# A change to a kernel

A Trainium2 kernel in raw Bass. Each change is traced through the code before it is run; then its result is given, and at the end why.

## The inputs

From the reference program:

~~~python
D_MODEL = 1024
BATCH = 1
SEQ = 256
DEPTH = 2
PLE_DIM = 256
EPS = 1e-6
N_ATTN_HEADS = 8
N_BUCKETS = 32
MAX_DISTANCE = 128
SC_WIDTH = D_MODEL // 2
CONV_WIDTH = 3
SWA_HEADS = N_ATTN_HEADS
SWA_KV_HEADS = 2
SWA_HEAD_DIM = (D_MODEL // 2) // SWA_HEADS
SWA_WINDOW = 128
SWA_BLOCK = 128
SWA_Q_WIDTH = SWA_HEADS * SWA_HEAD_DIM
SWA_KV_WIDTH = SWA_KV_HEADS * SWA_HEAD_DIM
D_IN_EVEN = 3 * SC_WIDTH + SWA_Q_WIDTH + 2 * SWA_KV_WIDTH
MOBA_HEADS = N_ATTN_HEADS
MOBA_HEAD_DIM = D_MODEL // MOBA_HEADS
MOBA_BLOCK = 256
MOBA_TOPK = 3
MOBA_Q_CHUNK = 32
D_FF = ((8 * D_MODEL // 3 + 127) // 128) * 128
N_EXPERTS = 8
TOP_K = 2
D_FF_EXPERT = 7 * D_MODEL // 2
N_EVEN = (DEPTH + 1) // 2
N_ODD = DEPTH // 2
kernel_name = "hybrid_conv_swa_moba_moe_trunk"
_drawn_inputs = setup_inputs
def setup_inputs(seed: int = 0) -> dict:
    key = jax.random.key(seed)
    ks = iter(jax.random.split(key, 40))
    f32 = jnp.float32
    def dense(shape, fan_in):
        return jax.random.normal(next(ks), shape, f32) * (fan_in ** -0.5)
    def gain(shape):
        return 1.0 + 0.05 * jax.random.normal(next(ks), shape, f32)
    return {
        "x": jax.random.normal(next(ks), (BATCH, SEQ, D_MODEL), f32),
        "p": jax.random.normal(next(ks), (DEPTH, BATCH, SEQ, PLE_DIM), f32),
        "rel_bias": 0.5 * jax.random.normal(next(ks), (N_BUCKETS, N_ATTN_HEADS), f32),
        "final_norm": gain((D_MODEL,)),
        "e_norm_mix": gain((N_EVEN, D_MODEL)),
        "e_w_in": dense((N_EVEN, D_MODEL, D_IN_EVEN), D_MODEL),
        "e_conv_w": dense((N_EVEN, CONV_WIDTH, SC_WIDTH), CONV_WIDTH),
        "e_sinks": 0.5 * jax.random.normal(next(ks), (N_EVEN, SWA_HEADS), f32),
        "e_w_out": dense((N_EVEN, SC_WIDTH + SWA_Q_WIDTH, D_MODEL), SC_WIDTH + SWA_Q_WIDTH),
        "e_norm_ffn": gain((N_EVEN, D_MODEL)),
        "e_ffn_gate": dense((N_EVEN, D_MODEL, D_FF), D_MODEL),
        "e_ffn_up": dense((N_EVEN, D_MODEL, D_FF), D_MODEL),
        "e_ffn_down": dense((N_EVEN, D_FF, D_MODEL), D_FF),
        "e_norm_ple": gain((N_EVEN, D_MODEL)),
        "e_ple_gate": dense((N_EVEN, D_MODEL, D_MODEL), D_MODEL),
        "e_ple_proj": dense((N_EVEN, PLE_DIM, D_MODEL), PLE_DIM),
        "o_norm_mix": gain((N_ODD, D_MODEL)),
        "o_w_qkv": dense((N_ODD, D_MODEL, 3 * D_MODEL), D_MODEL),
        "o_w_o": dense((N_ODD, D_MODEL, D_MODEL), D_MODEL),
        "o_norm_ffn": gain((N_ODD, D_MODEL)),
        "o_router": dense((N_ODD, D_MODEL, N_EXPERTS), D_MODEL),
        "o_exp_gate": dense((N_ODD, N_EXPERTS, D_MODEL, D_FF_EXPERT), D_MODEL),
        "o_exp_up": dense((N_ODD, N_EXPERTS, D_MODEL, D_FF_EXPERT), D_MODEL),
        "o_exp_down": dense((N_ODD, N_EXPERTS, D_FF_EXPERT, D_MODEL), D_FF_EXPERT),
        "o_norm_ple": gain((N_ODD, D_MODEL)),
        "o_ple_gate": dense((N_ODD, D_MODEL, D_MODEL), D_MODEL),
        "o_ple_proj": dense((N_ODD, PLE_DIM, D_MODEL), PLE_DIM),
    }
def setup_inputs(seed=0):
    import zlib
    import numpy as np
    out = dict(_drawn_inputs(seed))
    spreads = {}
    factors = {'e_sinks': 4.742, 'o_norm_ple': 66.872, 'e_norm_ple': 3.262, 'o_norm_mix': 2.96}
    for name, (base, spread) in spreads.items():
        noise = np.random.default_rng([zlib.crc32(name.encode()), seed]).standard_normal(out[name].shape)
        drawn = base * np.exp(spread * noise) if base else spread * noise
        out[name] = jnp.asarray(drawn.astype(out[name].dtype))
    for name, factor in factors.items():
        out[name] = (out[name] * factor).astype(out[name].dtype)
    return out
~~~

## The kernel

This version passes the check below. Parts that the changes do not touch are left out, as marked.

~~~python
from contextlib import ExitStack
import numpy as np
import concourse.bass as bass
from concourse import mybir
F32 = mybir.dt.float32
F32R = mybir.dt.float32r
I32 = mybir.dt.int32
ALU = mybir.AluOpType
ACT = mybir.ActivationFunctionType
AX = mybir.AxisListType.X
P = 128
SEQ, D, HEADS, BUCKETS, PLE = 256, 1024, 8, 32, 256
TT = SEQ // P
KC = D // P
EPS = 1e-6
HALF = 512
# ... lines 17 to 22 left out
PAIRS = D_FF // (2 * P)
EXPERTS, TOP_K, D_FFE = 8, 2, 3584
BLOCKS = D_FFE // HALF
EXTRA = 3
JOBS = EXPERTS + EXTRA
TILE = 2048
RAW, SPLIT = 6, 3
Q0_T, KV_T, CONV_T = 0, 2, 3
OUT0_T = 9
FFN_T = 13
PLE0_T = FFN_T + 3 * PAIRS
QK_T = PLE0_T + 5
V_T = QK_T + 8
OUT1_T = V_T + 4
PROJ1_T = OUT1_T + 4
MOE_T = PROJ1_T + 1
JOB_TILES = 6 * BLOCKS
# ... lines 40 to 65 left out
def trunk(nc, x, p, rel_bias, final_norm, e_norm_mix, e_w_in, e_conv_w, e_sinks, e_w_out,
# ... lines 67 to 72 left out
    with ExitStack() as ctx:
        def sb(name, shape, dt=F32):
            return ctx.enter_context(nc.sbuf_tensor(name, shape, dt))
        def sem(name):
            return ctx.enter_context(nc.semaphore(name))
# ... lines 78 to 81 left out
        xn = sb("xn", [P, TT, D])
# ... lines 83 to 92 left out
        gain = sb("gain", [P, 2, D])
# ... lines 94 to 98 left out
        ssq = sb("ssq", [P, 4, TT])
        rstd = sb("rstd", [P, TT])
# ... lines 101 to 136 left out
        bank = [ctx.enter_context(nc.psum_tensor(f"bank{i}", [P, HALF], F32)) for i in range(8)]
        tile_loaded = [sem(f"tile_loaded{i}") for i in range(RAW)]
        hi_made, lo_made, tile_used = sem("hi_made"), sem("lo_made"), sem("tile_used")
        x_loaded, cst_loaded = sem("x_loaded"), sem("cst_loaded")
        diag_in_loaded, aux_loaded = sem("diag_in_loaded"), sem("aux_loaded")
        first_gain_loaded = sem("first_gain_loaded")
        gain_loaded = [sem("gain_loaded0"), sem("gain_loaded1")]
        diag_ready, diag_copied = sem("diag_ready"), sem("diag_copied")
        diag_stored = [sem("diag_stored0"), sem("diag_stored1")]
        bias_loaded = [sem("bias_loaded0"), sem("bias_loaded1")]
        taps_ready, taps_made = sem("taps_ready"), sem("taps_made")
        pT_ready, p_hi_made, p_lo_made = sem("pT_ready"), sem("p_hi_made"), sem("p_lo_made")
        r_hi_made, r_lo_made = sem("r_hi_made"), sem("r_lo_made")
        memsets_done = sem("memsets_done")
        h_ready, squares_made, xn_ready = sem("h_ready"), sem("squares_made"), sem("xn_ready")
        xT_ready, x_hi_made, x_lo_made = sem("xT_ready"), sem("x_hi_made"), sem("x_lo_made")
        vec_step = sem("vec_step")
        q0_made, kv0_made, c_made, b_made = sem("q0_made"), sem("kv0_made"), sem("c_made"), sem("b_made")
        conv_hi_made, conv_lo_made, conv_made = sem("conv_hi_made"), sem("conv_lo_made"), sem("conv_made")
        qkv1_made = sem("qkv1_made")
        scores_ready, negmax_ready, exp_made = sem("scores_ready"), sem("negmax_ready"), sem("exp_made")
        probs_ready, probT_ready, probT_made = sem("probs_ready"), sem("probT_ready"), sem("probT_made")
        oT_ready, oT_hi_made, oT_lo_made = sem("oT_ready"), sem("oT_hi_made"), sem("oT_lo_made")
        silu_made, hid_made = sem("silu_made"), sem("hid_made")
        hid_hi_made, hid_lo_made = sem("hid_hi_made"), sem("hid_lo_made")
        gated_made = sem("gated_made")
        sig_made, proj_made = sem("sig_made"), sem("proj_made")
        logits_ready, route_exp_ready, route_exp_made = sem("logits_ready"), sem("route_exp_ready"), sem("route_exp_made")
        chosen_ready, ranks_ready, jobs_ready = sem("chosen_ready"), sem("ranks_ready"), sem("jobs_ready")
        pick_made, gather_ready, xg_hi_made, xg_lo_made = sem("pick_made"), sem("gather_ready"), sem("xg_hi_made"), sem("xg_lo_made")
        job_read = sem("job_read")
        pickT_ready, place_made = sem("pickT_ready"), sem("place_made")
        e_silu_made, e_hid_made = sem("e_silu_made"), sem("e_hid_made")
# ... lines 170 to 175 stand in the diff
            return eng.value_load(job_int[0:1, 3:4], min_val=EXPERTS, max_val=JOBS)
        def each_job(eng, body):
            with eng.Fori(0, EXPERTS) as j:
                body(j)
            n = job_count(eng)
            with eng.If(n > EXPERTS):
                with eng.Fori(EXPERTS, n) as j:
# ... lines 183 to 189 left out
            return [v[:, g] for g in range(SWA_KV)]
        def head_out(layer, hd, dst):
            if layer == 0:
# ... lines 193 to 201 stand in the diff
                if slot is not None or n >= RAW:
                    sp.wait_ge(lo_made, n - RAW + 1)
                slot = n % RAW if slot is None else slot
                sp.dma_start(raw[:, slot].rearrange("p (c n) -> p c n", c=src.shape[1]), src)\
                  .then_inc(tile_loaded[slot], 16)
            def cols_of(w, c0, n, k0=0, k=KC):
                return w[k0 * P:(k0 + k) * P, c0:c0 + n].rearrange("(c p) n -> p c n", p=P)
            def rows_of(w, pair):
                return w[pair * 2 * P:(pair + 1) * 2 * P, :].rearrange("(c p) n -> p c n", p=P)
            for t in range(TT):
                sp.dma_start(h[:, t], x[0, t * P:(t + 1) * P, :]).then_inc(x_loaded, 16)
# ... lines 213 to 244 left out
            def expert(j, e):
# ... lines 246 to 249 left out
                with sp.Fori(1, BLOCKS) as b:
                    for i, (w, k) in halves:
                        load(base + 6 * b + (i - 2), w[e, b, :, k:k + 4], slot=(MOE_T + 4 + i) % RAW)
                    for i in range(2):
                        load(base + 6 * b + (i + 2), ed[e, 2 * b + (i - 2)], slot=(MOE_T + 8 + i) % RAW)
                for i in range(2):
                    load(base + (JOB_TILES - 2 + i), ed[e, 2 * BLOCKS - 2 + i], slot=(MOE_T + 4 + i) % RAW)
            with sp.Fori(0, EXPERTS) as j:
                expert(j, j)
            nj = job_count(sp)
            with sp.If(nj > EXPERTS):
                with sp.Fori(EXPERTS, nj) as j:
                    expert(j, sp.value_load(job_int[0:1, bass.ds(j - EXPERTS, 1)], min_val=0, max_val=EXPERTS - 1))
# ... lines 263 to 269 stand in the diff
        def _(pool):
            def load_gain(i):
                pool.dma_start(gain[:, i % 2], bass.AP(tensor=gains[i].tensor, offset=gains[i].offset, ap=[[0, P], [1, D]]))\
# ... lines 273 to 286 left out
            def load_bias(layer):
                pool.wait_ge(diag_stored[layer], 16)
                for first, col, n in ((P, 0, P), (0, P, 2 * P)):
                    pool.dma_start(bias[:, :, col:col + n],
                                   bass.AP(tensor=diag_dram.tensor, offset=layer * HEADS * P * DIAGS + P - 1 + first,
                                           ap=[[DIAGS - 1, P], [P * DIAGS, HEADS], [1, n]])).then_inc(bias_loaded[layer], 16)
            store_diagonals(0)
            load_bias(0)
            store_diagonals(1)
# ... lines 296 to 302 stand in the diff
            act.dma_start(gain[:, 0], bass.AP(tensor=gains[0].tensor, offset=gains[0].offset, ap=[[0, P], [1, D]]))\
               .then_inc(first_gain_loaded, 16)
            act.dma_start(cst[:, :], consts).then_inc(cst_loaded, 16)
            def split(n, slot=None, rounds=None):
                slot = n % RAW if slot is None else slot
                rounds = n // RAW if rounds is None else rounds
                act.wait_ge(tile_loaded[slot], 16 * rounds + 16)
                act.activation(w_hi[:, slot % SPLIT], raw[:, slot], ACT.Copy).then_inc(hi_made, 1)
            def load_table(use, function):
                act.activation(table_probe[:, use:use + 1], cst[0:1, 0:1], function)
            def step(n, slot=None, rounds=None):
                act.wait_ge(tile_used, n + 1)
                split(n + SPLIT if slot is None else None, None if slot is None else (slot + SPLIT) % RAW, rounds)
# ... lines 316 to 322 stand in the diff
                for g, half, t, b in norm_groups(i):
                    act.wait_ge(xT_ready, 4 * i + g + 1)
                    act.activation(x_hi[:, 4 * half:4 * half + 4, t * P:(t + 1) * P],
                                   b[:, :].rearrange("p (c t) -> p c t", c=4), ACT.Copy).then_inc(x_hi_made, 1)
            def attention(layer, extra):
                first = layer * HEADS
                def exponentials(hd):
                    a = first + hd
                    s, st = score[:, a % 2], stat[:, a % 2]
                    act.wait_ge(negmax_ready, a + 1)
                    act.activation(s[:, 0:P], s[:, 0:P], ACT.Exp, bias=st[:, 1, 0:1], accum_out=st[:, 2, 0:1])
                    if layer == 0:
                        act.activation(st[:, 3, :], st[:, 1, :], ACT.Exp, bias=sink[:, hd:hd + 1])
                    act.activation(s[:, P:DIAGS], s[:, P:DIAGS], ACT.Exp, bias=st[:, 1, 1:2],
                                   accum_out=st[:, 2, 1:2]).then_inc(exp_made, 1)
                def output(hd):
                    act.wait_ge(oT_ready, first + hd + 1)
# ... lines 340 to 342 left out
                for hd in range(HEADS):
# ... lines 344 to 348 left out
                    act.wait_ge(probT_ready, first + hd + 1)
                    act.activation(probT[:, hd % 2], bank[6][:, 0:DIAGS], ACT.Copy).then_inc(probT_made, 1)
                output(HEADS - 1)
            def split_q():
                for n in range(2):
                    act.wait_ge(tile_loaded[n], 16)
                    for dst, src in zip(by_group(w_hi[:, n], True), by_group(raw[:, n], False)):
                        ins = act.activation(dst, src, ACT.Copy)
                    ins.then_inc(hi_made, 1)
# ... lines 358 to 407 left out
            ffn_up(FFN_T, 0, FFN_T % RAW, (rounds(FFN_T), rounds(FFN_T + 1)))
            ffn_hidden(0)
            with act.Fori(0, (PAIRS - 1) // 2) as r:
                for u in range(2):
                    n = FFN_T + 2 + 3 * u
# ... lines 413 to 427 stand in the diff
                step(QK_T + i)
                dst = (q1T if i < 4 else k1T)[:, 2 * (i % 4):2 * (i % 4) + 2]
                act.activation(dst, bank[i % 4][:, :].rearrange("p (j t) -> p j t", j=2), ACT.Copy).then_inc(qkv1_made, 1)
            def beside1(hd):
                i = hd
                if hd >= 4:
                    if hd != 6:
                        step(OUT1_T + (0, 1, None, 2)[hd - 4])
# ... lines 436 to 449 left out
            def gathered(j):
                act.wait_ge(gather_ready, j + 1)
                for half in range(2):
                    act.activation(x_hi[:, 4 * half:4 * half + 4, 0:P],
                                   bank[4 + half][:, :].rearrange("p (c t) -> p c t", c=4), ACT.Copy).then_inc(xg_hi_made, 1)
            def expert(j):
                done = JOB_TILES * j
                def st(k, b=None):
                    n = MOE_T + k
                    r = (n + SPLIT) // RAW + (JOB_TILES // RAW) * j
                    if b is None:
                        step(n + done, n % RAW, r)
                    else:
                        step(n + done + 6 * b, n % RAW, r + b)
                def silu_of():
                    act.activation(silu, bank[0][:, :], ACT.Silu).then_inc(e_silu_made, 1)
                def hidT_of(b):
                    act.wait_ge(hidT_ready, BLOCKS * j + b + 1)
                    act.activation(hidT_hi, bank[2][:, :].rearrange("p (c t) -> p c t", c=4), ACT.Copy).then_inc(hidT_hi_made, 1)
                st(0)
                st(1)
# ... lines 471 to 486 stand in the diff
                for half in range(2):
                    act.activation(y_sb[:, half * HALF:(half + 1) * HALF], bank[6 + half][:, :], ACT.Copy).then_inc(y_made, 1)
            gathered(0)
            nj = each_job(act, expert)
            load_table(4, ACT.Sigmoid)
# ... lines 492 to 499 stand in the diff
        def _(pe):
            def three(dst, stat_hl, mov_hl, start, stop, tick=None):
                for i, (a, b) in enumerate(PASSES):
                    mm = pe.matmul(dst, stat_hl[a], mov_hl[b], start=start and i == 0, stop=stop and i == 2)
                if tick is not None:
                    mm.then_inc(tick, 1)
            def w_tile(slot, n):
                return [w[:, slot % SPLIT].rearrange("p (c n) -> p c n", n=n) for w in (w_hi, w_lo)]
            def both(pair, *at):
                return [t[at] for t in pair]
            XHL, MHL = (x_hi, x_lo), (m_hi, m_lo)
# ... lines 511 to 521 stand in the diff
                w = w_tile(n, 2 * P)
                for t in range(TT):
                    for k in range(KC):
# ... lines 525 to 543 stand in the diff
                    mm.then_inc(xT_ready, 1)
            def attention(layer, qT_of, kT_of, v_of, extra):
                def scores(hd):
# ... lines 547 to 567 left out
                for hd in range(HEADS):
# ... lines 569 to 573 left out
                    for c in range(3):
                        mm = pe.transpose(bank[6][:, c * P:(c + 1) * P], score[:, a % 2, c * P:(c + 1) * P], ident)
                    mm.then_inc(probT_ready, 1)
# ... lines 577 to 579 left out
            pe.wait_ge(cst_loaded, 16)
            norm(0)
            pe.wait_ge(diag_in_loaded, 48)
# ... lines 583 to 590 stand in the diff
                    for k in range(4):
                        three(bank[j][:, 0:SEQ], both(w, ALL, k, slice(j * P, (j + 1) * P)), both(XHL, ALL, 4 * i + k), (i, k) == (0, 0), (i, k) == (1, 3),
                              tile_used if (j, k) == (3, 3) else None)
# ... lines 594 to 596 left out
            for l in range(2):
                for c in range(2):
                    for t in range(TT):
                        mm = pe.transpose(bank[6 + l][:, c * SEQ + t * P:c * SEQ + (t + 1) * P],
                                          p_raw[:, l, t, c * P:(c + 1) * P], ident)
                mm.then_inc(pT_ready, 1)
# ... lines 603 to 605 left out
            for k in range(KC):
                three(bank[4][:, 0:SEQ], both(w, ALL, k, slice(0, P)), both(XHL, ALL, k), k == 0, k == KC - 1)
            token_tile(KV_T, 5, P, P, tile_used)
            pe.wait_ge(kv0_made, 2)
            pe.wait_ge(q0_made, 4)
            def group(hd):
                return slice(SWA_D * (hd // 4), SWA_D * (hd // 4) + SWA_D)
            def out_tile(i):
                if i == 0:
# ... lines 615 to 621 stand in the diff
                elif hd % 2:
                    out_tile(hd // 2 - 2)
            def conv_tile(hd):
# ... lines 625 to 628 left out
                up_tile(CONV_T + hd, hd % 4)
# ... lines 630 to 632 left out
            attention(0, lambda hd: q0T[group(hd), hd % 4], lambda hd: k0T[group(hd)],
                      lambda hd: [v0[:, t, group(hd)] for t in range(TT)], beside)
            out_tile(2)
# ... lines 636 to 661 stand in the diff
                    pe.wait_ge(silu_made, 2 * r + (1 + u))
                    up_tile(n + 6 * r, 0, n)
                    pe.wait_ge(hid_made, 2 * r + (1 + u))
                    up_tile(n + 1 + 6 * r, 1, n + 1)
                    pe.wait_ge(hid_lo_made, 2 * r + (1 + u))
                    acc_down(n + 2 + 6 * r, HHL, n + 2, False)
            pe.wait_ge(hid_lo_made, PAIRS)
# ... lines 669 to 691 stand in the diff
                    token_tile(V_T + hd, hd, 0, 2 * P, tile_used)
                elif hd != 6:
                    out_tile((0, 1, None, 2)[hd - 4])
# ... lines 695 to 697 left out
            norm(4)
            pe.wait_ge(x_lo_made, 20)
# ... lines 700 to 713 left out
            def gather(j):
                pe.wait_ge(pick_made, j + 1)
                for c in range(KC):
                    for t in range(TT):
                        mm = pe.matmul(bank[4 + c // 4][:, (c % 4) * P:(c % 4 + 1) * P], xn[:, t, c * P:(c + 1) * P],
                                       pick[:, t], start=t == 0, stop=t == TT - 1)
                mm.then_inc(gather_ready, 1)
            def scatter(j):
                pe.wait_ge(y_made, 2 * j + 2)
                pe.wait_ge(place_made, j + 1)
                for q in range(4):
                    pe.matmul(bank[2 + q][:, :], place[:, (q // 2) * P:(q // 2 + 1) * P],
                              y_sb[:, (q % 2) * HALF:(q % 2 + 1) * HALF], start=True, stop=True).then_inc(scatter_ready, 1)
# ... lines 727 to 732 stand in the diff
                        for kk in range(4):
                            three(bank[i // 2][:, :], both(XHL, ALL, 4 * (i % 2) + kk, slice(0, P)), both(w, ALL, kk),
                                  (i % 2, kk) == (0, 0), (i % 2, kk) == (1, 3), tile_used if kk == 3 else None)
                def down(k, b, prev, stop):
                    pe.wait_ge(hidT_lo_made, BLOCKS * j + prev + 1)
                    for i in range(2):
                        n = MOE_T + k + i
                        wait_tile(n + JOB_TILES * j if b is None else n + JOB_TILES * j + 6 * b)
                        w = w_tile(n, D)
                        for kk in range(2):
                            for half in range(2):
                                for q, (s, m) in enumerate(PASSES):
                                    mm = pe.matmul(bank[6 + half][:, :], (hidT_hi, hidT_lo)[s][:, 2 * i + kk, :],
                                                   w[m][:, kk, half * HALF:(half + 1) * HALF], start=False,
                                                   stop=stop and (i, kk, q) == (1, 1, 2), skip_group_check=True)
                        mm.then_inc(tile_used, 1)
                def turn(b):
                    pe.wait_ge(e_hid_made, BLOCKS * j + b + 1)
                    for c in range(4):
                        mm = pe.transpose(bank[2][:, c * P:(c + 1) * P], hid[:, c * P:(c + 1) * P], ident)
                    mm.then_inc(hidT_ready, 1)
                pe.wait_ge(xg_lo_made, 2 * j + 2)
                up(0)
                scatter(j)
                for half in range(2):
                    for q in range(4):
# ... lines 759 to 772 stand in the diff
            gather(0)
            pe.wait_ge(proj_made, 4)
            nj = each_job(pe, expert)
            pe.wait_ge(xg_lo_made, 2 * nj + 2)
            scatter(nj)
            gate(5, GATE1_T + JOB_TILES * nj, GATE1_T)
        @block.vector
        def _(ve):
            steps = [0]
            def link(ins):
                ins.then_inc(vec_step, 1)
                steps[0] += 1
                ve.wait_ge(vec_step, steps[0])
            def split(n, slot=None):
                slot = n % RAW if slot is None else slot % RAW
# ... lines 788 to 805 stand in the diff
                if between is not None:
                    between()
                for g, half, t, b in norm_groups(i):
                    ve.wait_ge(x_hi_made, 4 * i + g + 1)
# ... lines 810 to 818 stand in the diff
            def attention(layer, scale, extra):
                first = layer * HEADS
                def maxima(hd):
                    a = first + hd
# ... lines 823 to 827 left out
                    link(ve.scalar_tensor_tensor(out=s, in0=bank[4 + a % 2][:, 0:DIAGS], scalar=scale, in1=bias[:, hd],
# ... lines 829 to 834 left out
                    else:
                        ve.tensor_scalar(st[:, 1, :], st[:, 0, :], -1.0, None, ALU.mult).then_inc(negmax_ready, 1)
                def output(hd):
                    ve.wait_ge(oT_hi_made, first + hd + 1)
# ... lines 839 to 841 left out
                for hd in range(HEADS):
# ... lines 843 to 851 left out
                    ve.tensor_scalar(s[:, P:DIAGS], s[:, P:DIAGS], st[:, 4, 1:2], None, ALU.mult).then_inc(probs_ready, 1)
# ... lines 853 to 859 left out
            def split_q(n):
                ve.wait_ge(hi_made, n + 1)
                for dst, src, hi in zip(by_group(w_lo[:, n], True), by_group(raw[:, n], False), by_group(w_hi[:, n], True)):
                    ins = ve.tensor_tensor(dst, src, hi, ALU.subtract)
                ins.then_inc(lo_made, 1)
# ... lines 865 to 884 left out
            def conv_tile(hd):
                i, part = hd // 3, hd % 3
                ve.wait_ge(tile_used, CONV_T + hd + 1)
                ps = bank[hd % 4][:, :].rearrange("p (j t) -> p j t", j=2)
                if part == 1:
                    ve.wait_ge(c_made, i + 1)
                    link(ve.tensor_tensor(cu[:, 2 * i:2 * i + 2, 2:SEQ + 2], c_sb, ps, ALU.mult))
                    for tap in range(3):
                        for j in range(2):
                            src, w = cu[:, 2 * i + j, tap:tap + SEQ], conv_w[:, 4 * tap + 2 * i + j:4 * tap + 2 * i + j + 1]
                            if tap == 0:
                                ins = ve.tensor_scalar(conv_y[:, j], src, w, None, ALU.mult)
                            else:
                                ins = ve.scalar_tensor_tensor(out=conv_y[:, j], in0=src, scalar=w, in1=conv_y[:, j],
                                                              op0=ALU.mult, op1=ALU.add)
                        link(ins)
                if part == 2:
                    ve.tensor_tensor(conv_a, conv_y, ps, ALU.mult).then_inc(conv_made, 1)
                    ve.wait_ge(conv_hi_made, i + 1)
                    ve.tensor_tensor(m_lo[:, 2 * i:2 * i + 2], conv_a, m_hi[:, 2 * i:2 * i + 2], ALU.subtract)\
                        .then_inc(conv_lo_made, 1)
                split(CONV_T + hd + SPLIT)
            conv_tile(0)
# ... lines 908 to 915 stand in the diff
                ve.wait_ge(tile_used, n + 1)
                ve.wait_ge(silu_made, i + 1)
                if not isinstance(i, int):
                    ve.wait_ge(hid_lo_made, i)
                ve.tensor_tensor(hid, silu, bank[1][:, :], ALU.mult).then_inc(hid_made, 1)
# ... lines 921 to 923 left out
            split(FFN_T + SPLIT)
            hidden(FFN_T + 1, 0)
            split(FFN_T + 1 + SPLIT)
            hidden_lo(0)
            with ve.Fori(0, (PAIRS - 1) // 2) as r:
                for u in range(2):
                    n = FFN_T + 2 + 3 * u
                    i = 1 + u + 2 * r
                    split(n + SPLIT + 6 * r, n + SPLIT)
                    hidden(n + 1 + 6 * r, i)
# ... lines 934 to 941 stand in the diff
                        b = 2 * t + half
                        ve.wait_ge(sig_made, 4 * l + b + 1)
                        ve.tensor_tensor(sig[:, b], sig[:, b], proj(b), ALU.mult).then_inc(gated_made, 1)
                    for half in range(2):
                        b = 2 * t + half
                        ve.wait_ge(gated_made, 4 * l + b + 1)
                        at = h[:, t, half * HALF:(half + 1) * HALF]
                        ins = ve.tensor_tensor(at, at, sig[:, b], ALU.add)
                    ins.then_inc(h_ready, 1)
            norm(2)
            for i in range(-1, 4):
                split(PLE0_T + i + SPLIT)
            embed(0, lambda b: bank[b][:, :])
            norm(3)
            split(PLE0_T + 4 + SPLIT)
            for i in range(8):
                split(QK_T + i + SPLIT)
            def beside1(hd):
                if hd < 4:
                    split(V_T + hd + SPLIT)
# ... lines 962 to 969 stand in the diff
            R = lambda a, n: route[:, a:a + n]
            logit = R(0, 16).rearrange("p (t e) -> p t e", t=TT)
# ... lines 972 to 990 left out
            ve.tensor_scalar(negtop, top, -1.0, None, ALU.mult).then_inc(route_exp_ready, 1)
# ... lines 992 to 1014 left out
            def picks(j):
                ve.tensor_copy(job[:, :, :, :], jobs[:, bass.ds(j, 1), :, :]).then_inc(job_read, 1)
                ve.wait_ge(job_read, j + 1)
                for t in range(TT):
                    ve.tensor_scalar(pick_g[:, t], iota, job[:, 0, 0, t:t + 1], job[:, 0, 1, t:t + 1], ALU.is_equal, ALU.mult)
                for t in range(TT):
                    ins = ve.tensor_scalar(pick[:, t], iota, job[:, 0, 0, t:t + 1], None, ALU.is_equal)
                ins.then_inc(pick_made, 1)
            def gathered(j):
                for half in range(2):
                    ve.wait_ge(xg_hi_made, 2 * j + (half + 1))
# ... lines 1026 to 1033 stand in the diff
                    if not last:
                        ins.then_inc(scatter_added, 1)
                    elif q % 2:
                        ins.then_inc(h_ready, 1)
            def expert(j):
                def lo(k, b=None):
                    n = MOE_T + k + SPLIT
                    split(n + JOB_TILES * j if b is None else n + JOB_TILES * j + 6 * b, n)
                def hidden_of(k, b, looped):
                    n = MOE_T + k + 1 + JOB_TILES * j
                    ve.wait_ge(tile_used, n + 6 * b if looped else n)
                    ve.wait_ge(e_silu_made, BLOCKS * j + b + 1)
                    ve.tensor_tensor(hid, silu, bank[1][:, :], ALU.mult).then_inc(e_hid_made, 1)
                def hidT_of(b):
                    ve.wait_ge(hidT_hi_made, BLOCKS * j + b + 1)
                    ve.tensor_tensor(hidT_lo, bank[2][:, :].rearrange("p (c t) -> p c t", c=4), hidT_hi,
                                     ALU.subtract).then_inc(hidT_lo_made, 1)
# ... lines 1051 to 1068 stand in the diff
            picks(0)
            split(PROJ1_T + SPLIT)
            ve.memset(y_sb[:, 0:HALF], 0.0).then_inc(y_made, 1)
            ve.memset(y_sb[:, HALF:D], 0.0).then_inc(y_made, 1)
            ve.memset(place, 0.0).then_inc(place_made, 1)
            link(ve.tensor_tensor(tmp, before, over.unsqueeze(1).broadcast_to((P, E, E)), ALU.mult))
            ve.tensor_reduce(orank, tmp, AX, ALU.add)
            link(ve.tensor_reduce(eid[:, 3:4], over, AX, ALU.add))
            for o in range(EXTRA):
                ins = ve.scalar_tensor_tensor(out=is_o[:, o], in0=orank, scalar=float(o), in1=over, op0=ALU.is_equal, op1=ALU.mult)
            link(ins)
            link(ve.tensor_scalar(eid[:, 3:4], eid[:, 3:4], float(EXPERTS), None, ALU.add))
            link(ve.tensor_tensor(eid_terms, is_o, eidx.unsqueeze(1).broadcast_to((P, EXTRA, E)), ALU.mult))
            for q, of in enumerate((pos1, gate)):
                for t in range(TT):
                    ins = ve.tensor_tensor(terms[:, q, t], is_o, of[:, t].unsqueeze(1).broadcast_to((P, EXTRA, E)), ALU.mult)
            link(ins)
            ve.tensor_reduce(eid[:, 0:EXTRA], eid_terms, AX, ALU.add)
            link(ve.tensor_reduce(sums, terms, AX, ALU.add))
            ve.tensor_scalar(jobs[:, E:JOBS, 0].rearrange("p o t -> p t o"), sums[:, 0], -1.0 - P, None, ALU.add)
            ve.tensor_copy(jobs[:, E:JOBS, 1].rearrange("p o t -> p t o"), sums[:, 1])
            link(ve.memset(jobs[:, JOBS], -1.0))
# ... lines 1091 to 1097 stand in the diff
            norm(6)
_INS = ["x", "p", "rel_bias", "final_norm", "e_norm_mix", "e_w_in", "e_conv_w", "e_sinks", "e_w_out",
        "e_norm_ffn", "e_ffn_gate", "e_ffn_up", "e_ffn_down", "e_norm_ple", "e_ple_gate", "e_ple_proj",
# ... lines 1101 to 1114 left out
~~~

## The check

Each version is built for the chip and then run in the instruction-level simulator with its race detector on. The run must end, and the outputs must be finite and agree with the reference within bounds. A version can fail by a data race, a semaphore race, a deadlock, NaN or inf, wrong values, a read of memory that it has not written, or a refusal by the build. The simulator fills memory that was never written with NaN and refuses most reads of bytes that still belong to an earlier tile.

## Change 1, to the kernel above

~~~diff
--- before.py
+++ after.py
@@ -170,6 +170,7 @@
         hidT_ready, hidT_hi_made, hidT_lo_made = sem("hidT_ready"), sem("hidT_hi_made"), sem("hidT_lo_made")
         y_made, scatter_ready, scatter_added = sem("y_made"), sem("scatter_ready"), sem("scatter_added")
         out_stored = sem("out_stored")
+        sum_ready = sem("sum_ready")
         block = ctx.enter_context(nc.Block())
         def job_count(eng):
             eng.wait_ge(jobs_ready, 1)
@@ -193,9 +194,12 @@
                 lanes = slice(SWA_D * (hd % 2), SWA_D * (hd % 2) + SWA_D)
                 return dst[lanes, 4 + hd // 2, :], bank[7][lanes, 0:SEQ]
             return dst[:, hd, :], bank[7][:, 0:SEQ]
+        QUARTERS = [(half, t) for half in range(2) for t in range(TT)]
         def norm_groups(i):
             first = 0 if i in (0, 3) else 4
-            return [(g, g // 2, g % 2, bank[first + g]) for g in range(4)]
+            return [(g, half, t, bank[first + g]) for g, (half, t) in enumerate(QUARTERS)]
+        def wait_sum(eng, done, b, n):
+            eng.wait_ge(*((tile_used, n + 1) if b == 3 else (sum_ready, 3 * done + b + 1)))
         @block.sync
         def _(sp):
             def load(n, src, slot=None):
@@ -263,7 +267,7 @@
             for i in range(4):
                 load(JOB_TILES * nj + (GATE1_T + i), rows_of(o_ple_gate[0], i), slot=(GATE1_T + i) % RAW)
             for t in range(TT):
-                sp.wait_ge(xn_ready, TT * 6 + t + 1)
+                sp.wait_ge(xn_ready, 4 * 6 + 2 * t + 2)
                 sp.dma_start(out[0, t * P:(t + 1) * P, :], xn[:, t]).then_inc(out_stored, 16)
             sp.wait_ge(out_stored, 16 * TT)
         @block.gpsimd
@@ -296,7 +300,7 @@
             pool.wait_ge(negmax_ready, HEADS)
             load_bias(1)
             for i in range(2, 7):
-                pool.wait_ge(xn_ready, TT * (i - 1))
+                pool.wait_ge(xn_ready, 4 * (i - 1))
                 load_gain(i)
         @block.scalar
         def _(act):
@@ -316,7 +320,7 @@
             def norm(i, between):
                 for t in range(TT):
                     act.wait_ge(*((h_ready, TT * (i - 1) + t + 1) if i else (x_loaded, 32)))
-                    act.activation(xn[:, t], h[:, t], ACT.Square, accum_out=ssq[:, 0, t:t + 1]).then_inc(squares_made, 1)
+                    act.activation(xn[:, t], h[:, t], ACT.Square, scale=D ** -0.5, accum_out=ssq[:, 0, t:t + 1]).then_inc(squares_made, 1)
                 if i == 6:
                     return
                 between()
@@ -413,15 +417,15 @@
                     ffn_up(n + 6 * r, 1 + u + 2 * r, n % RAW, (rounds(n) + r, rounds(n + 1) + r))
                     step(n + 2 + 6 * r, (n + 2) % RAW, rounds(n + 2) + r)
                     ffn_hidden(1 + u + 2 * r)
-            def sigmoids():
+            def sigmoids(done, n):
                 for b in range(4):
+                    wait_sum(act, done, b, n)
                     act.activation(sig[:, b], bank[4 + b][:, :], ACT.Sigmoid).then_inc(sig_made, 1)
             norm(2, lambda: step(PLE0_T - 1))
             for i in range(4):
                 step(PLE0_T + i)
             load_table(1, ACT.Sigmoid)
-            act.wait_ge(tile_used, PLE0_T + 5)
-            sigmoids()
+            sigmoids(2, PLE0_T + 4)
             load_table(2, ACT.Exp)
             norm(3, lambda: split(PLE0_T + 4 + SPLIT))
             for i in range(8):
@@ -471,16 +475,16 @@
                 silu_of()
                 st(2)
                 st(3)
-                hidT_of(0)
                 act.wait_ge(pickT_ready, j + 1)
                 act.activation(place, bank[3][:, 0:2 * P], ACT.Copy).then_inc(place_made, 1)
                 with act.Fori(1, BLOCKS) as b:
                     st(-2, b)
                     st(-1, b)
                     silu_of()
+                    hidT_of(b - 1)
                     for k in range(4):
                         st(k, b)
-                    hidT_of(b)
+                hidT_of(BLOCKS - 1)
                 gathered(j + 1)
                 st(JOB_TILES - 2)
                 st(JOB_TILES - 1)
@@ -492,8 +496,7 @@
             norm(5, lambda: None)
             n = GATE1_T + JOB_TILES * nj
             step(n, GATE1_T % RAW, (GATE1_T + SPLIT) // RAW + (JOB_TILES // RAW) * nj)
-            act.wait_ge(tile_used, n + 4)
-            sigmoids()
+            sigmoids(4, n + 3)
             norm(6, None)
         PASSES = ((0, 1), (1, 0), (0, 0))
         @block.tensor
@@ -511,11 +514,15 @@
             ALL = slice(None)
             def wait_tile(n):
                 pe.wait_ge(lo_made, n + 1)
-            def up_tile(n, b, slot=None):
+            def wait_chunks(norm, k):
+                pe.wait_ge(x_lo_made, 4 * norm + 2 + 2 * (k // 4))
+            def up_tile(n, b, slot=None, norm=None):
                 wait_tile(n)
                 w = w_tile(n if slot is None else slot, 2 * P)
                 for f in range(2):
                     for k in range(KC):
+                        if norm is not None and f == 0 and k in (0, 4):
+                            wait_chunks(norm, k)
                         three(bank[b][:, f * SEQ:(f + 1) * SEQ], both(w, ALL, k, slice(f * P, (f + 1) * P)),
                               both(XHL, ALL, k), k == 0, k == KC - 1, tile_used if (f, k) == (1, KC - 1) else None)
             def token_tile(n, b, first, cols, tick):
@@ -525,19 +532,19 @@
                         three(bank[b][:, t * cols:(t + 1) * cols], both(XHL, ALL, k, slice(t * P, (t + 1) * P)),
                               both(w, ALL, k, slice(first, first + cols)), k == 0, k == KC - 1,
                               tick if (t, k) == (TT - 1, KC - 1) else None)
-            def down_tile(n, a, c0, b0, start, stop, slot=None):
+            def down_tile(n, a, c0, b0, start, stop, slot=None, last=False):
                 wait_tile(n)
                 w = w_tile(n if slot is None else slot, D)
-                for kk in range(2):
-                    for t in range(TT):
-                        for half in range(2):
-                            three(bank[b0 + 2 * t + half][:, :], both(a, ALL, c0 + kk, slice(t * P, (t + 1) * P)),
-                                  both(w, ALL, kk, slice(half * HALF, (half + 1) * HALF)),
-                                  start and kk == 0, stop and kk == 1,
-                                  tile_used if (kk, t, half) == (1, TT - 1, 1) else None)
+                for b in range(4):
+                    t, half = b // 2, b % 2
+                    for kk in range(2):
+                        three(bank[b0 + b][:, :], both(a, ALL, c0 + kk, slice(t * P, (t + 1) * P)),
+                              both(w, ALL, kk, slice(half * HALF, (half + 1) * HALF)),
+                              start and kk == 0, stop and kk == 1,
+                              None if kk == 0 else tile_used if b == 3 else sum_ready if last else None)
             def norm(i):
                 for g, half, t, b in norm_groups(i):
-                    pe.wait_ge(xn_ready, TT * i + t + 1)
+                    pe.wait_ge(xn_ready, 4 * i + g + 1)
                     for c in range(4):
                         at = (4 * half + c) * P
                         mm = pe.transpose(b[:, c * P:(c + 1) * P], xn[:, t, at:at + P], ident)
@@ -583,8 +590,8 @@
             for l in range(2):
                 pe.matmul(bank[4 + l][0:HEADS, 0:DIAGS], rel[:, :], oh[:, l * DIAGS:(l + 1) * DIAGS],
                           start=True, stop=True).then_inc(diag_ready, 1)
-            pe.wait_ge(x_lo_made, 4)
             for i in range(2):
+                wait_chunks(0, 4 * i)
                 wait_tile(Q0_T + i)
                 w = w_tile(Q0_T + i, HALF)
                 for j in range(4):
@@ -615,7 +622,7 @@
                     pe.wait_ge(conv_lo_made, 2)
                 if i >= 2:
                     pe.wait_ge(oT_lo_made, 4 * i - 4)
-                down_tile(OUT0_T + i, MHL, 2 * i, 0, i == 0, i == 3)
+                down_tile(OUT0_T + i, MHL, 2 * i, 0, i == 0, i == 3, last=i == 3)
             def beside(hd):
                 if hd < 4:
                     conv_tile(hd + 2)
@@ -636,26 +643,27 @@
             out_tile(3)
             norm(1)
             HHL = (hid_hi, hid_lo)
-            pe.wait_ge(x_lo_made, 8)
-            up_tile(FFN_T, 0)
+            up_tile(FFN_T, 0, norm=1)
             up_tile(FFN_T + 1, 1)
-            pe.wait_ge(h_ready, TT)
             pe.wait_ge(memsets_done, 2)
             for b in range(4, 8):
                 for q in range(4):
                     pe.matmul(bank[b][:, q * P:(q + 1) * P], zeros_r[:, :], zeros_r[:, :], start=q == 0, stop=False,
                               skip_group_check=True)
-            def acc_down(n, a, slot, stop):
+            def acc_down(n, a, slot, last):
                 wait_tile(n)
                 w = w_tile(slot, D)
-                for kk in range(2):
-                    for t in range(TT):
-                        for half in range(2):
-                            for i, (s, m) in enumerate(PASSES):
-                                mm = pe.matmul(bank[4 + 2 * t + half][:, :], a[s][:, kk, t * P:(t + 1) * P],
-                                               w[m][:, kk, half * HALF:(half + 1) * HALF], start=False,
-                                               stop=stop and (kk, i) == (1, 2), skip_group_check=True)
-                mm.then_inc(tile_used, 1)
+                for b in range(4):
+                    t, half = b // 2, b % 2
+                    for kk in range(2):
+                        for i, (s, m) in enumerate(PASSES):
+                            mm = pe.matmul(bank[4 + b][:, :], a[s][:, kk, t * P:(t + 1) * P],
+                                           w[m][:, kk, half * HALF:(half + 1) * HALF], start=False,
+                                           stop=last and (kk, i) == (1, 2), skip_group_check=True)
+                    if b == 3:
+                        mm.then_inc(tile_used, 1)
+                    elif last:
+                        mm.then_inc(sum_ready, 1)
             with pe.Fori(0, (PAIRS - 1) // 2) as r:
                 for u in range(2):
                     n = FFN_T + 2 + 3 * u
@@ -669,23 +677,23 @@
             acc_down(PLE0_T - 1, HHL, PLE0_T - 1, True)
             def gate(i, n, at):
                 norm(i)
-                pe.wait_ge(x_lo_made, 4 * i + 4)
                 for g in range(4):
-                    down_tile(n + g, XHL, 2 * g, 4, g == 0, g == 3, at + g)
+                    if g in (0, 2):
+                        wait_chunks(i, 2 * g)
+                    down_tile(n + g, XHL, 2 * g, 4, g == 0, g == 3, at + g, last=g == 3)
             down_tile(PLE0_T, (p_hi[:, 0], p_lo[:, 0]), 0, 0, True, True)
             gate(2, PLE0_T + 1, PLE0_T + 1)
             norm(3)
-            pe.wait_ge(x_lo_made, 16)
             for i in range(8):
                 if i >= 4:
                     pe.wait_ge(qkv1_made, i - 3)
-                up_tile(QK_T + i, i % 4)
+                up_tile(QK_T + i, i % 4, norm=None if i else 3)
             pe.wait_ge(qkv1_made, 8)
             def out_tile(i):
                 if i == 0:
                     pe.wait_ge(qkv1_made, 12)
                 pe.wait_ge(oT_lo_made, HEADS + 2 * i + 2)
-                down_tile(OUT1_T + i, MHL, 2 * i, 0, i == 0, i == 3)
+                down_tile(OUT1_T + i, MHL, 2 * i, 0, i == 0, i == 3, last=i == 3)
             def beside1(hd):
                 if hd < 4:
                     wait_tile(V_T + hd)
@@ -727,6 +735,8 @@
             def expert(j):
                 def up(k, b=None):
                     for i in range(4):
+                        if b is not None and i == 2:
+                            turn(b - 1)
                         n = MOE_T + k + i
                         wait_tile(n + JOB_TILES * j if b is None else n + JOB_TILES * j + 6 * b)
                         w = w_tile(n, HALF)
@@ -759,14 +769,13 @@
                         pe.matmul(bank[6 + half][:, q * P:(q + 1) * P], zeros_r[:, :], zeros_r[:, :], start=q == 0,
                                   stop=False, skip_group_check=True)
                 pe.wait_ge(scatter_added, 4 * j + 2)
-                turn(0)
                 for t in range(TT):
                     mm = pe.transpose(bank[3][:, t * P:(t + 1) * P], pick_g[:, t], ident)
                 mm.then_inc(pickT_ready, 1)
                 with pe.Fori(1, BLOCKS) as b:
                     up(-2, b)
                     down(2, b, b - 1, False)
-                    turn(b)
+                turn(BLOCKS - 1)
                 pe.wait_ge(scatter_added, 4 * j + 4)
                 gather(j + 1)
                 down(JOB_TILES - 2, None, BLOCKS - 1, True)
@@ -788,18 +797,23 @@
                 ve.wait_ge(hi_made, n + 1)
                 ve.tensor_tensor(w_lo[:, slot % SPLIT], raw[:, slot], w_hi[:, slot % SPLIT], ALU.subtract).then_inc(lo_made, 1)
             def norm(i, between=None):
-                v, a, b, y = ssq[:, 0], ssq[:, 1], ssq[:, 2], rstd[:, :]
-                ve.wait_ge(squares_made, TT * i + 2)
-                link(ve.tensor_scalar(v, v, 1.0 / D, EPS, ALU.mult, ALU.add))
-                link(ve.tensor_scalar(y.bitcast(I32), v.bitcast(I32), 1, None, ALU.logical_shift_right))
-                link(ve.tensor_scalar(y.bitcast(I32), y.bitcast(I32), -1.0, float(0x5F3759DF), ALU.mult, ALU.add))
+                v, half_v, b = ssq[:, 0], ssq[:, 1], ssq[:, 2]
+                T = [slice(t, t + 1) for t in range(TT)]
+                ve.wait_ge(squares_made, TT * (i + 1))
+                link(ve.tensor_scalar(v, v, EPS, None, ALU.add))
+                ve.tensor_scalar(half_v, v, -0.5, None, ALU.mult)
+                link(ve.tensor_scalar(rstd[:, :].bitcast(I32), v.bitcast(I32), -0.5, float(0x5F3759DF), ALU.mult, ALU.add))
                 for _ in range(3):
-                    link(ve.tensor_tensor(a, y, y, ALU.mult))
-                    link(ve.scalar_tensor_tensor(out=b, in0=a, scalar=-0.5, in1=v, op0=ALU.mult, op1=ALU.mult))
-                    link(ve.scalar_tensor_tensor(out=y, in0=b, scalar=1.5, in1=y, op0=ALU.add, op1=ALU.mult))
+                    for t in T:
+                        ins = ve.tensor_scalar(b[:, t], rstd[:, t], rstd[:, t], half_v[:, t], ALU.mult, ALU.mult)
+                    link(ins)
+                    for t in T:
+                        ins = ve.tensor_scalar(rstd[:, t], b[:, t], 1.5, rstd[:, t], ALU.add, ALU.mult)
+                    link(ins)
                 ve.wait_ge(*((gain_loaded[i % 2], 16 * ((i + 1) // 2)) if i else (first_gain_loaded, 16)))
-                for t in range(TT):
-                    ve.scalar_tensor_tensor(out=xn[:, t], in0=h[:, t], scalar=rstd[:, t:t + 1], in1=gain[:, i % 2],
+                for half, t in QUARTERS if i < 6 else [(half, t) for t in range(TT) for half in range(2)]:
+                    at = slice(half * HALF, (half + 1) * HALF)
+                    ve.scalar_tensor_tensor(out=xn[:, t, at], in0=h[:, t, at], scalar=rstd[:, t:t + 1], in1=gain[:, i % 2, at],
                                             op0=ALU.mult, op1=ALU.mult).then_inc(xn_ready, 1)
                 if i == 6:
                     return
@@ -810,9 +824,10 @@
                     at = (slice(None), slice(4 * half, 4 * half + 4), slice(t * P, (t + 1) * P))
                     ve.tensor_tensor(x_lo[at], b[:, :].rearrange("p (c t) -> p c t", c=4), x_hi[at],
                                      ALU.subtract).then_inc(x_lo_made, 1)
-            def add_banks(first):
+            def add_banks(first, done, n):
                 for t in range(TT):
                     for half in range(2):
+                        wait_sum(ve, done, 2 * t + half, n)
                         at = h[:, t, half * HALF:(half + 1) * HALF]
                         ins = ve.tensor_tensor(at, at, bank[first + 2 * t + half][:, :], ALU.add)
                     ins.then_inc(h_ready, 1)
@@ -908,8 +923,7 @@
             conv_tile(1)
             attention(0, SWA_D ** -0.5, beside)
             split(OUT0_T + 2 + SPLIT)
-            ve.wait_ge(tile_used, OUT0_T + 4)
-            add_banks(0)
+            add_banks(0, 0, OUT0_T + 3)
             norm(1)
             split(OUT0_T + 3 + SPLIT)
             def hidden(n, i):
@@ -934,8 +948,7 @@
                     split(n + 1 + SPLIT + 6 * r, n + 1 + SPLIT)
                     split(n + 2 + SPLIT + 6 * r, n + 2 + SPLIT)
                     hidden_lo(i)
-            ve.wait_ge(tile_used, PLE0_T)
-            add_banks(4)
+            add_banks(4, 1, PLE0_T - 1)
             def embed(l, proj):
                 for t in range(TT):
                     for half in range(2):
@@ -962,8 +975,7 @@
                 elif hd != 6:
                     split(OUT1_T + (0, 1, None, 2)[hd - 4] + SPLIT)
             attention(1, MOBA_D ** -0.5, beside1)
-            ve.wait_ge(tile_used, OUT1_T + 4)
-            add_banks(0)
+            add_banks(0, 3, OUT1_T + 3)
             norm(4)
             split(OUT1_T + 3 + SPLIT)
             E = EXPERTS
@@ -1026,8 +1038,8 @@
                     at = x_lo[:, 4 * half:4 * half + 4, 0:P]
                     ve.tensor_tensor(at, bank[4 + half][:, :].rearrange("p (c t) -> p c t", c=4),
                                      x_hi[:, 4 * half:4 * half + 4, 0:P], ALU.subtract).then_inc(xg_lo_made, 1)
-            def scattered(j, last=False):
-                for q in range(4):
+            def scattered(j, quarters, last=False):
+                for q in quarters:
                     ve.wait_ge(scatter_ready, 4 * j + (q + 1))
                     at = h[:, q // 2, (q % 2) * HALF:(q % 2 + 1) * HALF]
                     ins = ve.tensor_tensor(at, at, bank[2 + q][:, :], ALU.add)
@@ -1051,18 +1063,20 @@
                 for k in range(3):
                     lo(k)
                 hidden_of(3, 0, False)
+                scattered(j, range(2))
                 lo(3)
-                scattered(j)
-                hidT_of(0)
+                scattered(j, range(2, 4))
                 ve.wait_ge(place_made, j + 2)
                 picks(j + 1)
                 with ve.Fori(1, BLOCKS) as b:
-                    for k in range(-2, 1):
-                        lo(k, b)
+                    lo(-2, b)
+                    lo(-1, b)
+                    hidT_of(b - 1)
+                    lo(0, b)
                     hidden_of(1, b, True)
                     for k in range(1, 4):
                         lo(k, b)
-                    hidT_of(b)
+                hidT_of(BLOCKS - 1)
                 gathered(j + 1)
                 lo(JOB_TILES - 2)
                 lo(JOB_TILES - 1)
@@ -1091,7 +1105,7 @@
             ve.tensor_copy(job_int[:, :], eid[0:1, :]).then_inc(jobs_ready, 1)
             gathered(0)
             nj = each_job(ve, expert)
-            scattered(nj, last=True)
+            scattered(nj, range(4), last=True)
             norm(5)
             split(GATE1_T + SPLIT + JOB_TILES * nj, GATE1_T + SPLIT)
             embed(1, lambda b: proj1[:, b])
~~~

### Trace

1. Hunks in order.
- Adds the semaphore `sum_ready`, the list `QUARTERS` and `wait_sum`.
- The SP store and pool gain waits move to four `xn_ready` ticks per norm.
- ACT: `Square` gets a scale, `sigmoids` waits per bank, and `hidT_of(b - 1)` moves after `silu_of()` of block b.
- PE: `wait_chunks` replaces full `x_lo_made` waits for Q0, FFN up, `gate` and QK. `down_tile` and `acc_down` go bank by bank and tick `sum_ready`. `pe.wait_ge(h_ready, TT)` is gone. `turn(b - 1)` moves inside `up`.
- VE: the reciprocal root is rewritten, `xn` is written by quarters, `add_banks` waits per bank, and `scattered` and `hidT_of` move.

2. `sum_ready` count. `down_tile` ticks at kk 1 only: banks 0 to 2 tick `sum_ready` when `last`, and bank 3 ticks `tile_used`. The five `last` uses run OUT0, FFN, gate(2), OUT1, gate(5). The waits use done = 0, 1, 2, 3, 4, so thresholds 1..3, 4..6, 7..9, 10..12, 13..15. `down_tile(PLE0_T, ...)` leaves `last` False and adds none. Only PE ticks it, in program order. The counts agree. While VE reads bank b, PE writes later banks, so this part makes no bank conflict.

3. `xn_ready`. Each norm ticks four times, giving 4i+1..4i+4 in `QUARTERS` order, and PE waits `4 * i + g + 1` for the same (half, t). For norm 6 the order is t-major: SP waits 26 for t=0 and 28 for t=1, both correct. Gain i reuses the slot of norm i-2, finished at 4(i-1), which is what the pool waits. Consistent.

4. VE root. `v` is sum/1024 because the activation squares h/32. The integer step computes -0.5·bits + 0x5F3759DF, which is the same guess up to fp32 rounding of a large integer. Then b = y·y·(-v/2) and y = (b + 1.5)·y, three times. `half_v` is written before the linked instruction and first read after that link. Pointer scalars are `[P, 1]` fp32 slices, which the Trainium skill allows as pairs of one dtype. Values hold.

5. Removed `h_ready` wait. Does anything still order the zeroing of banks 4 to 7 after norm 1's readers? `up_tile(FFN_T, 0, norm=1)` waits 6 at k=0 and 8 at k=4, both within f=0. All four x_lo reads have ended by then, and each followed its x_hi read. The bank 0 to 3 adds precede `xn_ready` through `h_ready`, `squares_made` and VE. Ordered.

6. Norm 3 and QK. Transposes sit in banks 0..3. `up_tile(QK_T, 0, norm=3)` writes bank 0 after `x_lo_made` 14, when g=0 and g=1 are read. By k=4 it waits 16, before bank 1, 2 or 3 is touched. Sound.

7. Expert loop. With `silu_of()` of block b ahead of `hidT_of(b - 1)`, is the earlier read of `silu` ordered? For b=1, PE passes `scatter_added` 4j+2 first, ticked by VE after `hidden_of(3, 0, False)`. For b≥2, tile -1 of block b is tile 5 of block b-1, split by `lo(2, b-1)` after `hidden_of(1, b-1, True)`; the FIFO VE queue places the read first, and `tile_used` carries it to ACT. Bank 0 is covered likewise through `lo(1, b-1)`. Is there a cycle? PE's `turn(b - 1)` at i=2 needs only `e_hid_made` from the earlier block; VE `lo(-1, b)` needs ACT's `st(-1, b)`, issued before the moved wait; `lo(0, b)` needs `st(0, b)`, after ACT's `hidT_of(b - 1)`, which needs the turn already issued. No cycle. Bank 2 in `turn(0)` follows the q=0 add, and bank 3 in the pick transpose follows q=1.

8. `gate(2)`. Norm 2 has first = 4: g=0 → bank 4, g=1 → 5 (half 0), g=2 → 6, g=3 → 7 (half 1). ACT reads each bank for `x_hi`, then VE for `x_lo`, ticking `x_lo_made` 9, 10, 11, 12. PE then runs `down_tile(n + g, XHL, 2 * g, 4, g == 0, ...)`, whose output is `bank[b0 + b]` with b = 0..3, i.e. banks 4, 5, 6, 7. Before g=0 it calls `wait_chunks(2, 0)`, threshold 4·2+2+0 = 10. The threshold 12 is waited only at g=2.

At 10, operand chunks 0 and 1 are ready and banks 4 and 5 have been read. Banks 6 and 7 still hold transposes that ACT and VE have yet to read. In g=0, PE reaches b=2 with `start and kk == 0` and writes bank 6, then bank 7. The question is whether another wait covers this.

9. The other wait in g=0 is `wait_tile(PLE0_T + 1)`, `lo_made` ≥ PLE0_T+2. D_FF is 2816, so PAIRS is 11 and PLE0_T = FFN_T+33. The last FFN trip has r=4, u=1, n+6r = FFN_T+29; its last split is FFN_T+31+3 = PLE0_T+1. That precedes `norm(2)` on VE, so the tile wait is already met and orders nothing after the x_lo subtractions. The next split, PLE0_T+2, follows `norm(2)` and is needed only at g=1. The transposes themselves are PE's own. Nothing therefore orders the g=0 writes to banks 6 and 7 against the ACT and VE reads for g=2 and g=3.

About twelve matmuls to banks 4 and 5 come before the first write to bank 6, so the timed values might survive. That is delay, not order. The Trainium skill's PSUM page says a TensorE write and a ScalarE or VectorE access to one bank × quadrant must be kept apart by semaphores and that the hardware does not arbitrate.

10. Same shape elsewhere. `gate(5)` waits 22 at g=0 and writes banks 4..7, with the same hole if its tile is already split; `split(GATE1_T + SPLIT ...)` comes after `norm(5)` but serves a later tile, so the hole stands. Q0 is the earliest case: norm 0 uses banks 0..3, and `wait_chunks(0, 0)` is 2 where 4 stood before. The i=0 loop writes `bank[j]` for j up to 3, while banks 2 and 3 are read for x ticks 3 and 4. Only `wait_tile(Q0_T)` could cover it, if VE's `split_q(0)` came after the x_lo loop; that call is in left-out lines. No printed later VE norm passes `between`.

11. Weighing. Counts, values and the expert reordering hold. Chunk waits were placed by operand readiness, yet the removed full waits also freed the transposed banks for overwriting. At `gate(2)` the printed lines leave banks 6 and 7 open on every schedule; Q0 possibly sooner. The forecast is an unordered PE write against ACT and VE reads in PSUM, reported by the race detector.

Verdict before the run: it fails with a data race (chance of passing: 5 in 100).

### Result

The version failed with a data race.

~~~text
PsumBankConflict: PSUM bank conflict (core 0): PE WRITE(bank2) and the earlier Activation READ(bank2) both use PSUM bank 2, partitions 0-31, and nothing orders them: the earlier instruction is Activation instruction #11 and engine PE is only synchronized with Activation instructions through #10.
Prior Instruction I-509 : ACT Activation wait:S[xT_ready]>=3 out=[dt.float32r@x_hi_set+1024:[[2048, 128], [256, 4], [1, 128]]] in=[dt.float32@bank2_set:[[512, 128], [1, 512]], 0, 1, 0] func=ActivationFunctionType.Copy  update:S[x_hi_made]++1
Current Instruction I-1331 :  PE Matmult out=[dt.float32@bank2_set:[[512, 128], [1, 256]]] in=[dt.float32r@x_lo_set:[[2048, 128], [1, 256]], dt.float32r@w_hi_set+256:[[6144, 128], [1, 128]]] start_tensor_calc=True stop_tensor_calc=False tile_size=(128, 128) tile_position=(0, 0) 
~~~

## Trying a fix

Step 10 found it: the PE write of bank 2 is the Q0 loop's i=0, j=2 matmul, and Activation #11 is norm 0's read for g=2. `wait_chunks(0, 0)` stops at 2. Steps 8 to 10 give the same hole at `gate(2)` and `gate(5)`.

~~~diff
--- before.py
+++ after.py
@@ -533,9 +533,11 @@
                               both(w, ALL, k, slice(first, first + cols)), k == 0, k == KC - 1,
                               tick if (t, k) == (TT - 1, KC - 1) else None)
-            def down_tile(n, a, c0, b0, start, stop, slot=None, last=False):
+            def down_tile(n, a, c0, b0, start, stop, slot=None, last=False, norm=None):
                 wait_tile(n)
                 w = w_tile(n if slot is None else slot, D)
                 for b in range(4):
                     t, half = b // 2, b % 2
+                    if norm is not None and b == 2:
+                        wait_chunks(norm, 4)
                     for kk in range(2):
                         three(bank[b0 + b][:, :], both(a, ALL, c0 + kk, slice(t * P, (t + 1) * P)),
@@ -596,4 +598,6 @@
                 w = w_tile(Q0_T + i, HALF)
                 for j in range(4):
+                    if (i, j) == (0, 2):
+                        wait_chunks(0, 4)
                     for k in range(4):
                         three(bank[j][:, 0:SEQ], both(w, ALL, k, slice(j * P, (j + 1) * P)), both(XHL, ALL, 4 * i + k), (i, k) == (0, 0), (i, k) == (1, 3),
@@ -681,5 +685,5 @@
                     if g in (0, 2):
                         wait_chunks(i, 2 * g)
-                    down_tile(n + g, XHL, 2 * g, 4, g == 0, g == 3, at + g, last=g == 3)
+                    down_tile(n + g, XHL, 2 * g, 4, g == 0, g == 3, at + g, last=g == 3, norm=None if g else i)
             down_tile(PLE0_T, (p_hi[:, 0], p_lo[:, 0]), 0, 0, True, True)
             gate(2, PLE0_T + 1, PLE0_T + 1)
~~~

Banks 2 and 3 in Q0, and banks 6 and 7 in both gates, are now overwritten only after `x_lo_made` reaches 4 * norm + 4, so after the VE subtractions and the ACT copies before them. The first two banks still start at the earlier count. The kernel before the change waited for these counts ahead of the same matmuls, so no cycle is added. A second fault in the expert loop or the new root, hidden until now, remains the main risk. Chance of passing: 85 in 100.

The patched version passed the check.

The run confirms that Q0 no longer conflicts and that the expert loop and the new root hold. It shows neither gate hunk alone to be needed, and the patched version was not run on a chip. The patch cures the fault: it adds the missing order at banks 2 and 3 and at banks 6 and 7. The matmuls into the first two banks at i = 0 in Q0 and at g = 0 in `gate` keep the early start. Every later matmul of those loops, g = 1 into banks 4 and 5 included, now follows the full count, because PE issues them in order. The `gate` wait at g = 2 and the Q0 wait at i = 1 are now redundant.

## Why change 1 failed

The rule, in both the message and the Trainium skill's PSUM page, is that two engines on one bank and quadrant need an order. Before the change, `pe.wait_ge(x_lo_made, 4)` supplied it for Q0 and `4 * i + 4` for `gate`. The page says an overlap would give an error and wrong data. Whether 24 matmuls into banks 0 and 1 delay PE enough is not run.

The trace in hindsight. Step 10 named the pair that the message reports, but left open whether `wait_tile(Q0_T)` covered it, because the `split_q` call is left out; the message settles that it did not.

Steps 8 and 9 built the finding on `gate(2)`, a later place with the same fault. Their count of the splits recounts correctly, but the failing run reported Q0 first, so that hole was not shown by a run of its own. The patched version closes the Q0 hole and the one in both gates.

To carry over. When a wait for a whole normalised input is split into per-chunk waits, check for each PSUM bank the consumer writes, not just for each operand it reads, that the waits already passed cover that bank's last ACT and VE reads.
